# A change to a kernel

A Trainium2 kernel in raw Bass. Each change is traced through the code before it is run; then its result is given, and at the end why.

## The inputs

From the reference program:

~~~python
D_MODEL = 1024
BATCH = 1
SEQ = 1024
DEPTH = 2
DEC_BATCH = 1
DEC_SEQ = 32
PAST_LEN = 512
CHUNK = 64
N_EVEN = (DEPTH + 1) // 2
N_ODD = DEPTH // 2
SSM_WIDTH = D_MODEL // 2
SSM_GROUP = 16
SSM_GROUPS = SSM_WIDTH // SSM_GROUP
SSM_STATE = 64
DT_MIN = 1e-3
DT_MAX = 1e-1
HEAD_DIM = 64
N_HEADS = (D_MODEL // 2) // HEAD_DIM
N_KV_HEADS = 2
GQ = N_HEADS // N_KV_HEADS
WINDOW = 128
WINDOW_CHUNKS = WINDOW // CHUNK
ROPE_THETA = 10000.0
EVEN_IN = SSM_WIDTH + (N_HEADS + 2 * N_KV_HEADS) * HEAD_DIM
CONV_WIDTH = 3
N_MEM = 256
X_HEADS = 4
X_HEAD_DIM = D_MODEL // X_HEADS
D_FF = 2816
EPS = 1e-6
NEG = -1e30
kernel_name = 'hybrid_s5_swa_shortconv_stream_step'
F32 = jnp.float32
~~~

The reference program's inputs, by name, type and shape:

~~~text
x_prompt: float32 [1, 1024, 1024]
x_sample: float32 [1, 32, 1024]
mem_prompt: float32 [1, 256, 1024]
cache_win_k: float32 [1, 1, 128, 2, 64]
cache_win_v: float32 [1, 1, 128, 2, 64]
state_ssm_re: float32 [1, 1, 32, 64]
state_ssm_im: float32 [1, 1, 32, 64]
state_conv_mix: float32 [1, 1, 2, 1024]
state_conv_ffn: float32 [2, 1, 2, 2816]
cache_mem_k: float32 [2, 1, 256, 4, 256]
cache_mem_v: float32 [2, 1, 256, 4, 256]
norm_mix: float32 [2, 1024]
norm_xattn: float32 [2, 1024]
norm_ffn: float32 [2, 1024]
norm_final: float32 [1024]
w_in_even: float32 [1, 1024, 1280]
w_out_even: float32 [1, 1024, 1024]
ssm_a_re: float32 [1, 32, 64]
ssm_a_im: float32 [1, 32, 64]
ssm_log_dt: float32 [1, 32, 64]
ssm_b_re: float32 [1, 32, 64, 16]
ssm_b_im: float32 [1, 32, 64, 16]
ssm_c_re: float32 [1, 32, 16, 64]
ssm_c_im: float32 [1, 32, 16, 64]
ssm_d: float32 [1, 32, 16]
w_glu: float32 [1, 512, 512]
attn_sinks: float32 [1, 8]
w_in_odd: float32 [1, 1024, 3072]
conv_mix_w: float32 [1, 3, 1024]
w_out_odd: float32 [1, 1024, 1024]
xattn_wq: float32 [2, 1024, 1024]
xattn_wkv: float32 [2, 1024, 2048]
xattn_wo: float32 [2, 1024, 1024]
ffn_w_up: float32 [2, 1024, 5632]
ffn_conv_w: float32 [2, 3, 2816]
ffn_w_down: float32 [2, 2816, 1024]
~~~

## The kernel

This version passes the check below. Parts that the changes do not touch are left out, as marked.

~~~python
from contextlib import ExitStack
import numpy as np
import concourse.bass as bass
from concourse import mybir
F32, F32R, I32 = mybir.dt.float32, mybir.dt.float32r, mybir.dt.int32
ALU = mybir.AluOpType
ACT = mybir.ActivationFunctionType
AX = mybir.AxisListType
P = 128
D, KT = 1024, 8
SEQ, DEC = 1024, 32
NCH, CW = 3, 354
TW = NCH * CW
S0 = TW - DEC
F_FF, FT = 2816, 22
NMEM = 256
HEADS = 4
CK, NCK = 8, SEQ // 8
# ... lines 19 to 25 stand in the diff
for _name, _b, _tl in PHASES:
    N0[_name], T0[_name] = _n, _t
    _n, _t = _n + _b, _t + _tl
NBLOCKS, NTILES = _n, _t
NEXT = {a[0]: b[0] for a, b in zip(PHASES, PHASES[1:])}
COLS = {}
# ... lines 32 to 37 left out
NCOL = _c
INP = ["k", "v", "Rk", "u0", "VT", "u1", "u2", "u3", "q0", "q1", "Rq0", "q2", "Rq1", "q3", "Rq2", "Rq3"]
INP_BLOCKS = [x for x in INP if x[0] != "R" and x != "VT"]
class Steps:
    def __init__(self, sem, names):
        self.sem, self.n = sem, len(names)
        self.k = {x: i + 1 for i, x in enumerate(names)}
    def at(self, name, i=0):
        return self.sem, i * self.n + self.k[name]
# ... lines 47 to 55 left out
def build(nc, a):
    with ExitStack() as ctx:
        cursor = [16512]
        def place(name, shape, dt=F32, offset=None):
            size = (4 * int(np.prod(shape[1:])) + 31) // 32 * 32
            if offset is None:
                offset = cursor[0]
                cursor[0] += size
            return nc.alloc_sbuf_tensor_at(name, shape, dt, offset=(offset + 31) // 32 * 32)
        def region(start, limit):
            start = (start + 31) // 32 * 32
            pos = [start]
            def put(name, shape, dt=F32):
                t = place(name, shape, dt, offset=pos[0])
                pos[0] += (4 * int(np.prod(shape[1:])) + 31) // 32 * 32
                assert pos[0] <= limit, (name, pos[0] - limit)
                return t
            return put
        def sem(name):
            return ctx.enter_context(nc.semaphore(name))
        X = place("X", [P, KT, TW])
        xh_off = cursor[0]
        XH = place("XH", [P, KT, TW], F32R)
# ... lines 79 to 90 stand in the diff
        IDENT = place("IDENT", [P, P])
        ONES = place("ONES", [P, P])
        EPSC = place("EPSC", [P, 1])
        RHO8 = place("RHO8", [P, 16])
        SMALL = place("SMALL", [P, 64])
        arena, end = cursor[0], 229344
        put = region(arena, end)
        MR = put("MR", [P, KT, NMEM])
        MH = put("MH", [P, KT, NMEM], F32R)
        ML = put("ML", [P, KT, NMEM], F32R)
# ... lines 101 to 103 left out
        put = region(xh_off, x_end)
        PR, PI = put("PR", [P, 16, 8, 16]), put("PI", [P, 16, 8, 16])
# ... lines 106 to 110 left out
        CR, CI, NCI = put("CR", [P, 16, 16]), put("CI", [P, 16, 16]), put("NCI", [P, 16, 16])
# ... lines 112 to 114 left out
        put = region(hh_off, hh_end)
        ERP, EIP = put("ERP", [P, 16, NCK + 1]), put("EIP", [P, 16, NCK + 1])
        put = region(arena, end)
        UJ = put("UJ", [P, 4, CK, CC])
# ... lines 119 to 147 stand in the diff
        put = region(arena, end)
        SQ = put("SQ", [P, 2, TW])
        XQ = put("XQ", [P, 2, TW])
        KX = put("KX", [P, 2, 2, NMEM])
        VX = put("VX", [P, 2, 2, 2, P])
        PX, PXT, OX = put("PX", [P, 2, NMEM]), put("PXT", [P, 2, 2, P]), put("OX", [P, 2, NMEM])
        NX = put("NX", [P, 3, 4])
        put = region(arena + (2 * 4 * TW + 31) // 32 * 32, end)
# ... lines 156 to 161 left out
        PS = ctx.enter_context(nc.psum_tensor("PS", [P, 8, 512], F32))
        def pset(s):
            return PS[:, 3 * s:3 * s + 3, 0:CW]
        def col(name, j=0, w=1):
            c = COLS[name][0] + j
            return COL[:, c:c + w]
        def tiled(x):
            return x.rearrange("p (c w) -> p c w", c=NCH)
# ... lines 170 to 174 left out
        tile_done = sem("tile_done")
# ... lines 176 to 187 left out
        add = {q: sem(f"add_{q}") for q in ADDS}
        names = []
        for x in INP:
# ... lines 191 to 194 left out
            elif x[0] == "u":
                names += [x, x + "P", x + "S"]
            elif x != "VT":
                names += [x]
        ivec = Steps(sem("inp_vec"), names)
# ... lines 200 to 209 stand in the diff
                        + [s + str(j) for j in four for s in ("sig", "hi")])
        glu_vec = Steps(sem("glu_vec"), ["z"] + [f"bl{j}" for j in four] + [f"gl{j}" for j in four]
                        + [s + str(j) for j in four for s in ("mul", "lo")])
        xv, xa, xp, xld, xz = {}, {}, {}, {}, {}
        for l in (0, 1):
            xv[l] = Steps(sem(f"x{l}_vec"), ["q0", "q1"] + [f"{s}{t}" for k in range(12) for s, t in (
# ... lines 216 to 222 left out
        for l in (0, 1):
            fv[l] = Steps(sem(f"f{l}_vec"), ["gate0", "w0", "st0", "a0", "b0", "c0", "sm0", "hid0", "gate1", "lo0", "w1", "st1",
                                             "a1", "b1", "c1", "sm1", "hid1", "lo1"])
            fa[l] = Steps(sem(f"f{l}_act"), [s + str(e) for e in (0, 1) for s in ("silu", "na", "nb", "hi")])
            fz[l] = sem(f"f{l}_zeroed")
        cv = Steps(sem("c1_vec"), [s + str(e) for e in (0, 1) for s in ("cc", "zc", "w", "st", "a", "b", "c", "cr", "hid", "lo")])
        ca = Steps(sem("c1_act"), [s + str(e) for e in (0, 1) for s in ("na", "nb", "hi")])
        cz = sem("c1_zeroed")
# ... lines 231 to 237 stand in the diff
            def chain(s):
                count = [0]
                def do(ins):
                    count[0] += 1
                    ins.then_inc(s, 1)
                    dv.wait_ge(s, count[0])
                    return count[0]
                do.count = count
                return do
# ... lines 247 to 253 left out
            R = [AS[:, k, :] for k in range(24)]
# ... lines 255 to 261 left out
            def exp(out, x, k, r, p):
# ... lines 263 to 351 left out
            mark["P"] = do(dv.tensor_tensor(PI[:], PI[:], T1[:], ALU.add))
# ... lines 353 to 368 left out
            def last_adds(ph, first_tile, nxt):
                for m in range(KT + 1):
                    if m < KT:
                        dv.wait_ge(tile_done, first_tile + m)
                        dv.wait_ge(add[ph], ADDS[ph] - 2 * KT + m + 1)
                        dv.tensor_tensor(tiled(X[:, m, :]), tiled(X[:, m, :]), pset(m % 2), ALU.add).then_inc(add[ph], 1)
                    if m >= 1 and nxt != "fin":
                        norm_lo(nxt, m - 1)
            dv.wait_ge(kv_copy, 32)
            dv.wait_ge(tile_done, N0["inp"])
# ... lines 379 to 389 left out
            for j, x in enumerate(INP):
                ps = pset(j % 2)
                if x != "VT":
                    dv.wait_ge(tile_done, T0["inp"] + j + 1)
# ... lines 394 to 411 left out
                elif x[0] == "R":
# ... lines 413 to 415 left out
                    dv.tensor_tensor(tiled(dst), ps, tiled(SIN[:]), ALU.mult).then_inc(ivec.sem, 1)
                    dv.wait_ge(*ivec.at(y))
                    dv.tensor_tensor(qr, qr, COS[:], ALU.mult).then_inc(ivec.sem, 1)
                    dv.wait_ge(*ivec.at("cos_" + y))
                    if y == "k":
                        dv.tensor_tensor(KB[:, P:P + SEQ], LNV[:, 0:SEQ], qr[:, 0:SEQ], ALU.add).then_inc(ivec.sem, 1)
# ... lines 422 to 515 stand in the diff
                dv.memset(HH[:, :, SEQ:S0].bitcast(F32), 0.0).then_inc(xz[l], 1)
                dv.memset(HL[:, :, SEQ:S0].bitcast(F32), 0.0).then_inc(xz[l], 1)
                dv.wait_ge(xz[l], 2)
                def head(i, first):
# ... lines 520 to 681 left out
        def _(pe):
# ... lines 683 to 695 left out
            def block_b(n, s, marks, H=HH, L=HL, k0=0):
                pe.wait_ge(w_lo, n + 1)
                for o in range(4):
                    pe.wait_ge(*marks[o])
                    def lhs(k):
                        return (WH[:, s, k * 512 + o * P:k * 512 + (o + 1) * P], WL[:, s, k * 512 + o * P:k * 512 + (o + 1) * P])
                    for k in range(2):
                        wh, wl = lhs(k)
                        for c in range(NCH):
                            mm = mms(PS[:, 3 * (o % 2) + c, 0:CW], wh, wl, chunk(H[:, k0 + k, :], c), chunk(L[:, k0 + k, :], c),
                                     k == 0, k == 1)
                    mm.then_inc(tile_done, 1)
# ... lines 708 to 746 left out
            for q in range(2):
                for t in range(16):
# ... lines 749 to 751 left out
                    mm = pe.matmul(o, PI[r, t].rearrange("p i c -> p (i c)"), NCI[r, t, :], start=False, stop=True, skip_group_check=True)
# ... lines 753 to 756 left out
            for j, x in enumerate(INP):
# ... lines 758 to 760 left out
                if x == "VT":
                    pe.wait_ge(*ivec.at("v"))
                    for t in range(9):
                        w = P if t < 8 else DEC
                        c0 = t * P if t < 8 else S0
                        mm = pe.transpose(PS[0:w, 3 * s + t // 4, (t % 4) * P:(t % 4 + 1) * P], VTT[:, c0:c0 + w], IDENT[:])
                    mm.then_inc(tile_done, 1)
                elif x[0] == "R":
# ... lines 769 to 771 left out
                    for c in range(NCH):
                        mm = pe.matmul(PS[:, 3 * s + c, 0:CW], ROT[:], chunk(QR[:, QSLOT[x[1:]], :], c), start=True, stop=True)
                    mm.then_inc(tile_done, 1)
                else:
                    if j == 0:
                        pe.wait_ge(n_lo["inp"], KT)
                    tile_a(n, n % 2, s)
                    n += 1
# ... lines 780 to 832 stand in the diff
                if g >= 8:
                    pe.wait_ge(ssm_act, g - 7)
                r = slice(64 * q, 64 * q + 64)
# ... lines 836 to 863 stand in the diff
                def head(i, first):
                    for s in (0, 1):
                        pe.wait_ge(w_lo, i * 4 + (n + s + 1))
                        if first:
# ... lines 868 to 879 left out
                    for k in range(12):
                        t = k
                        if t < 9:
# ... lines 883 to 885 left out
                            for d in range(2):
                                mm = pe.matmul(PS[0:nq, t % 2, 0:NMEM], XQ[:, d, c0:c0 + nq], KX[:, st, d, :], start=(d == 0), stop=(d == 1))
# ... lines 888 to 966 left out
                a_tile(n, 0, 0, (add["f0"], 87), wait_x=q)
                a_tile(n + 1, 1, 1, (add["f0"], 88))
# ... lines 969 to 1003 left out
        def _(pool):
# ... lines 1005 to 1016 left out
            def blocks(upto):
                lo, hi = done[0] // 2, upto // 2
                with pool.Fori(lo, hi) as i:
                    for s in (0, 1):
                        lo_block(i * 2 + s, s)
                done[0] = upto
# ... lines 1023 to 1028 stand in the diff
                for b in range(2):
                    for m in range(4):
                        sum_squares(nxt, 4 * b + m)
                    if nxt != "fin":
# ... lines 1033 to 1035 left out
        def _(act):
            def hi_block(n, s):
                act.wait_ge(w_raw[s], (n - s) * 8 + 16)
                act.activation(WH[:, s, :], WR[:, s, :], ACT.Copy).then_inc(w_hi, 1)
            def step(n, s, tiles):
                act.wait_ge(tile_done, tiles)
                hi_block(n + 2, s)
# ... lines 1043 to 1096 left out
            act.dma_start(KB[:, 1152:1280], a["past_k"]).then_inc(mix_ld, 16)
            act.dma_start(VB[:, 9, :], a["past_v"]).then_inc(mix_ld, 16)
            act.wait_ge(ready, 2)
            for m in range(KT):
                norm_tile("inp", m, (x_ld, 16))
# ... lines 1102 to 1108 stand in the diff
                if x == "VT":
                    s = j % 2
                    act.wait_ge(tile_done, T0["inp"] + j + 1)
                    act.wait_ge(zeroed, mark["Z"])
                    act.activation(VB[:, 1:9, :].rearrange("p (b s) c -> p b (s c)", b=2), PS[:, 3 * s:3 * s + 2, :], ACT.Copy).then_inc(iact.sem, 1)
                    act.activation(VB[0:DEC, 10, :], PS[0:DEC, 3 * s + 2, 0:P], ACT.Copy).then_inc(iact.sem, 1)
# ... lines 1115 to 1177 stand in the diff
                act.activation(GY[:, j, S0:TW].rearrange("p (c j) -> p c j", j=CK), UJ[:, j, :, NCK + 1:CC].rearrange("p j c -> p c j"),
# ... lines 1179 to 1184 stand in the diff
                if o:
                    act.wait_ge(*glu_vec.at(f"mul{o - 1}"))
                act.activation(tiled(LNV[:]), pset(o % 2), ACT.Sigmoid).then_inc(glu_act.sem, 1)
# ... lines 1188 to 1194 stand in the diff
                        if whole and m == 6:
                            act.wait_ge(tile_done, whole)
# ... lines 1197 to 1206 stand in the diff
                def loads(h):
                    for st, src in ((0, "memkv"), (1, "smemkv")):
                        act.dma_start(KX[:, st].rearrange("p d m -> p (d m)"), a[src][2 * l][:, bass.ds(h * 512, 512)]).then_inc(xld[l], 16)
                        act.dma_start(VX[:, st].rearrange("p d m e -> p (d m e)"), a[src][2 * l + 1][:, bass.ds(h * 512, 512)]).then_inc(xld[l], 16)
                def head(i, first=False, last=False):
# ... lines 1212 to 1215 left out
                    for k in range(12):
                        t = k
                        if t < 9:
# ... lines 1219 to 1222 left out
                            act.activation(PX[0:nq, t % 2, :], PS[0:nq, t % 2, 0:NMEM], ACT.Exp, bias=NX[0:nq, t % 3, 1:2], scale=1.0 / 16,
                                           accum_out=NX[0:nq, t % 3, 2:3]).then_inc(ac.sem, 1)
# ... lines 1225 to 1322 left out
def _layout(i):
# ... lines 1324 to 1327 left out
    def rows2(w):
        n = w.shape[0]
        return w.reshape(n // 256, 2, P, 2, 512).transpose(0, 3, 2, 1, 4).reshape(-1, P, BLK)
# ... lines 1331 to 1333 left out
    inp = {"k": kblocks(k)[0], "v": kblocks(v)[0]}
    inp.update({f"u{t}": kblocks(u)[t] for t in range(4)})
    inp.update({f"q{t}": kblocks(q)[t] for t in range(4)})
    wg = f["w_glu"][0].reshape(4, P, 2, 256).transpose(2, 1, 0, 3).reshape(2, P, BLK)
    wo = f["w_out_even"][0]
    wo = np.concatenate([wo[:512], wo[512:][pair]])
# ... lines 1340 to 1346 stand in the diff
            aa = a_of(g)
            blocks.append(aa[0])
            if g:
                blocks.extend(down[2 * g - 2:2 * g])
            blocks.extend(aa[1:])
# ... lines 1352 to 1365 left out
    cols = np.zeros((P, NCOL), np.float32)
    def put(name, x):
        c, n = COLS[name]
        cols[:, c:c + n] = x.reshape(P, n)
    for nm, key in (("mix", "norm_mix"), ("x", "norm_xattn"), ("f", "norm_ffn")):
# ... lines 1371 to 1379 left out
    for nm, key in (("a_re", "ssm_a_re"), ("a_im", "ssm_a_im"), ("log_dt", "ssm_log_dt")):
# ... lines 1381 to 1400 left out
    rot = np.zeros((P, P), np.float32)
# ... lines 1402 to 1452 left out
~~~

## The check

Each version is built for the chip and then run in the instruction-level simulator with its race detector on. The run must end, and the outputs must be finite and agree with the reference within bounds. A version can fail by a data race, a semaphore race, a deadlock, NaN or inf, wrong values, a read of memory that it has not written, or a refusal by the build. The simulator fills memory that was never written with NaN and refuses most reads of bytes that still belong to an earlier tile. The race detector takes semaphore waits and drains, with what follows from them, as order. Queue order serves between TensorE's matmuls and transposes, except in the row-tile case below; on another engine it does not order a compute instruction's write after an earlier compute instruction's read, whatever the distance. It also counts as data races, when nothing orders them, two engines on one PSUM bank and 32-partition quadrant, reads included; two matmuls from different row tiles of one tiling mode into one bank and quadrant; and two Pool instructions in which different Q7 cores both read or both write the same 16 partitions, the cores being counted from each operand's start partition. A wait on an engine's compute instruction covers its earlier compute instructions. Most reads of SBUF or PSUM bytes last written under another tensor's name are refused, padding included.

## Change 1, to the kernel above

~~~diff
--- before.py
+++ after.py
@@ -19,7 +19,7 @@
 CC = NCK + 1 + DEC // CK
 NEG = -1e30
 BLK = 1024
-PHASES = [("kv", 32, 32), ("inp", 10, 16), ("glu", 2, 4), ("out", 8, 32), ("x0", 16, 40), ("f0", 66, 132),
+PHASES = [("kv", 32, 32), ("inp", 10, 16), ("outb", 4, 16), ("glu", 2, 4), ("outa", 4, 16), ("x0", 16, 40), ("f0", 66, 132),
           ("c1", 32, 56), ("x1", 16, 40), ("f1", 66, 132)]
 N0, T0 = {}, {}
 _n = _t = 0
@@ -79,12 +79,14 @@
         XL = place("XL", [P, KT, TW], F32R)
         x_end = cursor[0]
         WR = place("WR", [P, 2, BLK])
+        wh_off = cursor[0]
         WH = place("WH", [P, 2, BLK], F32R)
         WL = place("WL", [P, 2, BLK], F32R)
         hh_off = cursor[0]
         HH = place("HH", [P, 2, TW], F32R)
         HL = place("HL", [P, 2, TW], F32R)
         hh_end = cursor[0]
+        rstd_off = cursor[0]
         RSTD = place("RSTD", [P, TW])
         LNV = place("LNV", [P, TW])
         COL = place("COL", [P, NCOL])
@@ -119,29 +121,28 @@
         Q = put("Q", [P, 4, TW])
         KB = put("KB", [P, 1408])
         VB = put("VB", [P, 11, P])
-        SMX = put("SMX", [P, 64])
+        SMX = put("SMX", [P, 2, 64])
         MASK = put("MASK", [P, 3, 256])
         ROT = put("ROT", [P, P])
         VTT = put("VTT", [P, TW])
+        QS = put("QS", [P, 4, P])
+        OS = put("OS", [P, 512])
         put = region(hh_off, hh_end)
         COS, SIN = put("COS", [P, TW]), put("SIN", [P, TW])
         QR = put("QR", [P, 2, TW])
+        UG = place("UG", [P, 32, CC], offset=arena)
+        SB = place("SB", [P, 2, 8, 256], offset=wh_off)
+        PT = place("PT", [P, 8, 2, P], offset=rstd_off)
         put = region(xh_off, x_end)
-        UG = put("UG", [P, 32, CC])
-        bt_off = xh_off + 4 * 32 * CC
-        QS, KS, VS = put("QS", [P, 4, P]), put("KS", [P, 256]), put("VS", [P, 2, P])
-        SB = put("SB", [P, 8, 256])
-        PT = put("PT", [P, 8, 2, P])
-        OS = put("OS", [P, 512])
-        put = region(bt_off, x_end)
         BT = put("BT", [P, 2, 16, P])
         ER, EI = put("ER", [P, 16, NCK + 1]), put("EI", [P, 16, NCK + 1])
         HR, HI = put("HR", [P, 16, CC + 1]), put("HI", [P, 16, CC + 1])
-        CM = place("CM", [P, 2, 16, P], offset=bt_off)
-        TM = place("TM", [P, 32, P], offset=arena)
+        TM = put("TM", [P, 32, P])
+        KS = put("KS", [P, 256])
+        CM = place("CM", [P, 2, 16, P], offset=xh_off)
         TMR = place("TMR", [P, CK, 512], offset=hh_off)
         put = region(hh_off, hh_end)
-        S1, S2 = put("S1", [P, 16, NCK]), put("S2", [P, 16, NCK])
+        S1, S2 = put("S1", [P, 16, NCK + DEC // CK]), put("S2", [P, 16, NCK + DEC // CK])
         GY = place("GY", [P, 4, TW], offset=hh_off)
         put = region(arena + 4 * 4 * CK * CC, end)
         GH, GL = put("GH", [P, 4, TW], F32R), put("GL", [P, 4, TW], F32R)
@@ -200,10 +201,16 @@
         iact = Steps(sem("inp_act"), ["VTa", "VTb"])
         zeroed, tm_made = sem("mixer_zeroed"), sem("tm_made")
         mix_ld, uj_out, ug_in = sem("mix_loads"), sem("u_to_dram"), sem("u_by_group")
-        att_act = Steps(sem("att_act"), ["QS", "KS", "VS"] + [f"exp{h}" for h in range(8)] + ["esink", "PTa", "PTb", "YB"])
-        att_vec = Steps(sem("att_vec"), ["s0", "s1", "s2", "s3", "max", "maxs", "neg", "ds", "sum", "rec", "PTc", "PTd", "OS"])
-        att_pe = Steps(sem("att_pe"), ["S", "PTa", "PTb", "PTc", "PTd", "PV", "OT"])
-        ssm_ld, cm_ld, ssm_pe, ssm_vec, ssm_act = (sem("ssm_" + x) for x in ("loads", "cm_load", "pe", "vec", "act"))
+        aa_act = Steps(sem("scores_act"), ["QS", "KS"] + [f"exp{h}" for h in range(8)] + ["esink"])
+        aa_vec = Steps(sem("scores_vec"), ["s0", "s1", "s2", "s3", "max", "maxs", "neg", "ds"])
+        aa_pe = Steps(sem("scores_pe"), ["S"])
+        ab_act = Steps(sem("values_act"), ["PTa", "PTb", "YB"])
+        ab_vec = Steps(sem("values_vec"), ["sum", "rec", "PTc", "PTd", "OS"])
+        ab_pe = Steps(sem("values_pe"), ["PTa", "PTb", "PTc", "PTd", "PV", "OT"])
+        ssm_ld, cm_ld = sem("ssm_loads"), sem("ssm_cm_load")
+        ssm_v, ssm_copy = sem("ssm_v"), sem("ssm_v_copied")
+        ssm_rot, ssm_scan = sem("ssm_rotation"), sem("ssm_scan")
+        ssm_y, ssm_act = sem("ssm_y"), sem("ssm_y_copied")
         y_out, y_in, small_out = sem("y_to_dram"), sem("y_back"), sem("new_state_out")
         four = range(4)
         glu_act = Steps(sem("glu_act"), [f"bh{j}" for j in four] + [s + str(j) for j in four for s in ("gp", "gs", "gh")]
@@ -231,7 +238,7 @@
         st_out = {q: sem(f"{q}_state_out") for q in ("f0", "c1", "f1")}
         outs = sem("outputs")
         fin = sem("fin_y")
-        mark = {}
+        mark = {"H": 26, "S": 30}
         block = ctx.enter_context(nc.Block())
         @block.vector
         def _(dv):
@@ -422,94 +429,87 @@
                         dv.tensor_tensor(KB[:, 1280:1312], LNV[:, S0:TW], qr[:, S0:TW], ALU.add).then_inc(ivec.sem, 1)
                     else:
                         dv.tensor_tensor(dst, dst, qr, ALU.add).then_inc(ivec.sem, 1)
-            def att_tile(i, nq, kind):
-                dv.wait_ge(*att_pe.at("S", i))
-                for b in range(4):
-                    dv.scalar_tensor_tensor(out=SB[0:nq, 2 * b:2 * b + 2, :], in0=PS[0:nq, b, :].rearrange("p (h k) -> p h k", h=2),
-                                            scalar=0.125, in1=MASK[0:nq, kind, :].unsqueeze(1).to_broadcast([nq, 2, 256]),
-                                            op0=ALU.mult, op1=ALU.add).then_inc(att_vec.sem, 1)
-                dv.wait_ge(*att_vec.at("s3", i))
-                dv.tensor_reduce(SMX[0:nq, 0:8], SB[0:nq], AX.X, ALU.max).then_inc(att_vec.sem, 1)
-                dv.wait_ge(*att_vec.at("max", i))
-                dv.tensor_tensor(SMX[0:nq, 0:8], SMX[0:nq, 0:8], col("sink", 0, 8)[0:nq], ALU.max).then_inc(att_vec.sem, 1)
-                dv.wait_ge(*att_vec.at("maxs", i))
-                dv.tensor_scalar(SMX[0:nq, 8:16], SMX[0:nq, 0:8], -1.0, None, ALU.mult).then_inc(att_vec.sem, 1)
-                dv.tensor_tensor(SMX[0:nq, 40:48], col("sink", 0, 8)[0:nq], SMX[0:nq, 0:8], ALU.subtract).then_inc(att_vec.sem, 1)
-                dv.wait_ge(*att_act.at("esink", i))
-                dv.tensor_tensor(SMX[0:nq, 32:40], SMX[0:nq, 16:24], SMX[0:nq, 24:32], ALU.add).then_inc(att_vec.sem, 1)
-                dv.wait_ge(*att_vec.at("sum", i))
-                dv.reciprocal(SMX[0:nq, 48:56], SMX[0:nq, 32:40]).then_inc(att_vec.sem, 1)
-                for b, nm in ((2, "PTc"), (3, "PTd")):
-                    dv.wait_ge(*att_pe.at(nm, i))
-                    dv.tensor_copy(PT[:, 2 * b:2 * b + 2, :, 0:nq],
-                                   PS[:, 4 + b, :].rearrange("p (h k q) -> p h k q", h=2, k=2)[:, :, :, 0:nq]).then_inc(att_vec.sem, 1)
-                dv.wait_ge(*att_pe.at("PV", i))
-                dv.wait_ge(*att_vec.at("rec", i))
-                dv.tensor_tensor(OS[0:nq, :].rearrange("p (j g d) -> p j g d", j=4, g=2), PS[0:nq, 0, :].rearrange("p (j g d) -> p j g d", j=4, g=2),
-                                 SMX[0:nq, 48:56].rearrange("p (g j) -> p j g", g=2).unsqueeze(3).to_broadcast([nq, 4, 2, 64]),
-                                 ALU.mult).then_inc(att_vec.sem, 1)
-            att_tile(0, P, 0)
-            with dv.Fori(1, 8) as i:
-                att_tile(i, P, 1)
-            att_tile(8, DEC, 2)
-            dv.wait_ge(*att_act.at("YB", 8))
-            dv.wait_ge(ssm_ld, 64)
-            do = chain(ssm_vec)
-            do(dv.memset(HR[:, :, 0], 0.0))
-            do(dv.memset(HI[:, :, 0], 0.0))
+            def att(k, s, nq=P, kind=1, values=True, scores=True):
+                j, z, nj = k - 1, 1 - s, P
+                if scores:
+                    dv.wait_ge(*aa_pe.at("S", k))
+                    if not (isinstance(k, int) and k < 2):
+                        dv.wait_ge(*ab_pe.at("PTd", k - 2))
+                    for b in range(4):
+                        dv.scalar_tensor_tensor(out=SB[0:nq, s, 2 * b:2 * b + 2, :], in0=PS[0:nq, b, :].rearrange("p (h k) -> p h k", h=2),
+                                                scalar=0.125, in1=MASK[0:nq, kind, :].unsqueeze(1).to_broadcast([nq, 2, 256]),
+                                                op0=ALU.mult, op1=ALU.add).then_inc(aa_vec.sem, 1)
+                if values:
+                    nj = P if scores else DEC
+                    dv.wait_ge(*aa_act.at("esink", j))
+                    dv.tensor_tensor(SMX[0:nj, z, 32:40], SMX[0:nj, z, 16:24], SMX[0:nj, z, 24:32], ALU.add).then_inc(ab_vec.sem, 1)
+                    dv.wait_ge(*ab_vec.at("sum", j))
+                    dv.reciprocal(SMX[0:nj, z, 48:56], SMX[0:nj, z, 32:40]).then_inc(ab_vec.sem, 1)
+                    for b, nm in ((2, "PTc"), (3, "PTd")):
+                        dv.wait_ge(*ab_pe.at(nm, j))
+                        dv.tensor_copy(PT[:, 2 * b:2 * b + 2, :, 0:nj],
+                                       PS[:, 2 + b, :].rearrange("p (h k q) -> p h k q", h=2, k=2)[:, :, :, 0:nj]).then_inc(ab_vec.sem, 1)
+                if scores:
+                    dv.wait_ge(*aa_vec.at("s3", k))
+                    dv.tensor_reduce(SMX[0:nq, s, 0:8], SB[0:nq, s], AX.X, ALU.max).then_inc(aa_vec.sem, 1)
+                    dv.wait_ge(*aa_vec.at("max", k))
+                    dv.tensor_tensor(SMX[0:nq, s, 0:8], SMX[0:nq, s, 0:8], col("sink", 0, 8)[0:nq], ALU.max).then_inc(aa_vec.sem, 1)
+                    dv.wait_ge(*aa_vec.at("maxs", k))
+                    dv.tensor_scalar(SMX[0:nq, s, 8:16], SMX[0:nq, s, 0:8], -1.0, None, ALU.mult).then_inc(aa_vec.sem, 1)
+                    dv.tensor_tensor(SMX[0:nq, s, 40:48], col("sink", 0, 8)[0:nq], SMX[0:nq, s, 0:8], ALU.subtract).then_inc(aa_vec.sem, 1)
+                if values:
+                    dv.wait_ge(*ab_pe.at("PV", j))
+                    dv.wait_ge(*ab_vec.at("rec", j))
+                    dv.tensor_tensor(OS[0:nj, :].rearrange("p (j g d) -> p j g d", j=4, g=2), PS[0:nj, 6, :].rearrange("p (j g d) -> p j g d", j=4, g=2),
+                                     SMX[0:nj, z, 48:56].rearrange("p (g j) -> p j g", g=2).unsqueeze(3).to_broadcast([nj, 4, 2, 64]),
+                                     ALU.mult).then_inc(ab_vec.sem, 1)
+            att(0, 0, kind=0, values=False)
+            att(1, 1)
+            dv.memset(HR[:, :, 0], 0.0).then_inc(ssm_scan, 1)
+            dv.memset(HI[:, :, 0], 0.0).then_inc(ssm_scan, 1)
             for k in range(32):
-                dv.wait_ge(ssm_pe, k + 1)
-                dv.tensor_copy((HR, HI)[k % 2][:, k // 2, 1:CC + 1], PS[:, k % 8, 0:CC]).then_inc(ssm_vec, 1)
-            do.count[0] += 32
-            dv.wait_ge(ssm_vec, do.count[0])
-            dv.wait_ge(tm_made, 1)
-            mult, plus, sub = ALU.mult, ALU.add, ALU.subtract
+                dv.wait_ge(ssm_v, k + 1)
+                dv.tensor_copy((HR, HI)[k % 2][:, k // 2, 1:CC + 1], PS[:, 4 + k % 4, 0:CC]).then_inc(ssm_copy, 1)
+            with dv.Fori(1, 3) as i:
+                att(i * 2, 0)
+                att(i * 2 + 1, 1)
+            dv.wait_ge(ssm_rot, 12)
             for lo, w, init in ((1, NCK, None), (NCK + 2, DEC // CK, ("h0_re", "h0_im"))):
-                hr, hi = HR[:, :, lo:lo + w], HI[:, :, lo:lo + w]
-                er, ei = ER[:, :, 1:w + 1], EI[:, :, 1:w + 1]
-                s1, s2 = S1[:, :, 0:w], S2[:, :, 0:w]
-                do(dv.tensor_tensor(s1, er, hr, mult))
-                do(dv.tensor_tensor(s2, ei, hi, mult))
-                do(dv.tensor_tensor(s1, s1, s2, plus))
-                do(dv.tensor_tensor(s2, er, hi, mult))
-                do(dv.tensor_tensor(hr, ei, hr, mult))
-                do(dv.tensor_tensor(s2, s2, hr, sub))
                 for t in range(16):
                     for s, h, nm in ((S1, HR, 0), (S2, HI, 1)):
-                        dv.tensor_tensor_scan(h[:, t, lo:lo + w], RHO8[:, t:t + 1].to_broadcast([P, w]), s[:, t, 0:w],
-                                              col(init[nm], t) if init else 0.0, mult, plus).then_inc(ssm_vec, 1)
-                do.count[0] += 32
-                dv.wait_ge(ssm_vec, do.count[0])
-                do(dv.tensor_tensor(s1, er, hr, mult))
-                do(dv.tensor_tensor(s2, ei, hi, mult))
-                do(dv.tensor_tensor(hi, er, hi, mult))
-                do(dv.tensor_tensor(hr, ei, hr, mult))
-                do(dv.tensor_tensor(hi, hi, hr, plus))
-                do(dv.tensor_tensor(hr, s1, s2, sub))
-            do(dv.tensor_copy(HR[:, :, NCK + 1], col("h0_re", 0, 16)))
-            mark["H"] = do(dv.tensor_copy(HI[:, :, NCK + 1], col("h0_im", 0, 16)))
-            for k, (h, c) in enumerate(((HR, NCK), (HI, NCK), (HR, CC), (HI, CC))):
-                mark["S"] = do(dv.tensor_copy(SMALL[:, 16 * k:16 * k + 16], h[:, :, c]))
+                        dv.tensor_tensor_scan(h[:, t, lo:lo + w], RHO8[:, t:t + 1].to_broadcast([P, w]), s[:, t, 0 if init is None else NCK:][:, 0:w],
+                                              col(init[nm], t) if init else 0.0, ALU.mult, ALU.add).then_inc(ssm_scan, 1)
+            att(6, 0)
+            att(7, 1)
+            att(8, 0, nq=DEC, kind=2)
+            att(9, 1, scores=False)
+            dv.wait_ge(*ab_act.at("YB", 8))
+            dv.wait_ge(ssm_rot, mark["H"])
             dv.memset(GY[:, :, SEQ:S0], 0.0).then_inc(glu_vec.sem, 1)
             for j in range(4):
                 dv.wait_ge(*glu_act.at(f"bh{j}"))
-                dv.tensor_tensor(XL[:, 4 + j, :], Q[:, j, :], XH[:, 4 + j, :].bitcast(F32), ALU.subtract).then_inc(glu_vec.sem, 1)
-            for j in range(4):
-                dv.wait_ge(*glu_act.at(f"gh{j}"))
-                dv.tensor_tensor(GL[:, j, :], GY[:, j, :], GH[:, j, :].bitcast(F32), ALU.subtract).then_inc(glu_vec.sem, 1)
+                dv.tensor_tensor(XL[:, j, :], Q[:, j, :], XH[:, j, :].bitcast(F32), ALU.subtract).then_inc(glu_vec.sem, 1)
+            def out_add(c, tile):
+                m = c % KT
+                dv.wait_ge(tile_done, tile)
+                if c >= KT:
+                    dv.wait_ge(add["out"], c - KT + 1)
+                dv.tensor_tensor(tiled(X[:, m, :]), tiled(X[:, m, :]), pset(m % 2), ALU.add).then_inc(add["out"], 1)
+            for c in range(16):
+                out_add(c, T0["outb"] + c + 1)
+                if c in (8, 10, 12, 14):
+                    j = (c - 8) // 2
+                    dv.wait_ge(*glu_act.at(f"gh{j}"))
+                    dv.tensor_tensor(GL[:, j, :], GY[:, j, :], GH[:, j, :].bitcast(F32), ALU.subtract).then_inc(glu_vec.sem, 1)
             for j in range(4):
                 dv.wait_ge(*glu_act.at(f"sig{j}"))
                 dv.wait_ge(*glu_vec.at(f"gl{j}"))
                 dv.tensor_tensor(GY[:, j, :], GY[:, j, :], LNV[:], ALU.mult).then_inc(glu_vec.sem, 1)
                 dv.wait_ge(*glu_act.at(f"hi{j}"))
-                dv.tensor_tensor(XL[:, j, :], GY[:, j, :], XH[:, j, :].bitcast(F32), ALU.subtract).then_inc(glu_vec.sem, 1)
-            for g in range(3):
-                for m in range(KT):
-                    dv.wait_ge(tile_done, T0["out"] + 8 * g + m + 1)
-                    if g:
-                        dv.wait_ge(add["out"], 8 * g - 7 + m)
-                    dv.tensor_tensor(tiled(X[:, m, :]), tiled(X[:, m, :]), pset(m % 2), ALU.add).then_inc(add["out"], 1)
-            last_adds("out", T0["out"] + 25, "x0")
+                dv.tensor_tensor(XL[:, 4 + j, :], GY[:, j, :], XH[:, 4 + j, :].bitcast(F32), ALU.subtract).then_inc(glu_vec.sem, 1)
+            for c in range(16, 24):
+                out_add(c, T0["outa"] + c - 15)
+            last_adds("out", T0["outa"] + 9, "x0")
             def cross(l, prev, nxt):
                 q, v, ac, te = f"x{l}", xv[l], xa[l], xp[l]
                 t0 = T0[q]
@@ -780,53 +780,74 @@
                     if j == 0:
                         norm_total("inp")
             pe.wait_ge(*ivec.at("rot_q3"))
-            def att_tile(i, nq, first=False):
-                pe.wait_ge(*att_act.at("VS", i))
-                if not first:
-                    pe.wait_ge(*att_act.at("YB", i - 1))
-                for g in range(2):
-                    r = slice(64 * g, 64 * g + 64)
-                    for j in range(4):
-                        mm = pe.matmul(PS[0:nq, 2 * g + j // 2, (j % 2) * 256:(j % 2) * 256 + 256], QS[r, j, 0:nq], KS[r, :],
-                                       start=True, stop=True)
-                mm.then_inc(att_pe.sem, 1)
-                pe.wait_ge(*att_act.at("exp7", i))
+            def att(k, s, nq=P, values=True, scores=True, vb=None):
+                j, z, nj = k - 1, 1 - s, P if scores else DEC
+                if scores:
+                    pe.wait_ge(*aa_act.at("KS", k))
+                    if not (isinstance(k, int) and k == 0):
+                        pe.wait_ge(*aa_vec.at("s3", j))
+                    for g in range(2):
+                        r = slice(64 * g, 64 * g + 64)
+                        for h in range(4):
+                            mm = pe.matmul(PS[0:nq, 2 * g + h // 2, (h % 2) * 256:(h % 2) * 256 + 256], QS[r, h, 0:nq], KS[r],
+                                           start=True, stop=True)
+                    mm.then_inc(aa_pe.sem, 1)
+                if not values:
+                    return
+                pe.wait_ge(*aa_act.at("exp7", j))
                 for b in range(4):
+                    if b >= 2:
+                        pe.wait_ge(*ab_act.at(("PTa", "PTb")[b - 2], j))
+                        pe.nop(nofuse=True)
                     for h in (2 * b, 2 * b + 1):
                         for kt in range(2):
-                            mm = pe.transpose(PS[:, 4 + b, ((h % 2) * 2 + kt) * P:((h % 2) * 2 + kt) * P + nq],
-                                              SB[0:nq, h, kt * P:(kt + 1) * P], IDENT[0:nq, 0:nq])
-                    mm.then_inc(att_pe.sem, 1)
-                pe.wait_ge(*att_vec.at("PTd", i))
-                pe.wait_ge(*att_act.at("PTb", i))
+                            mm = pe.transpose(PS[:, 4 + b % 2, ((h % 2) * 2 + kt) * P:((h % 2) * 2 + kt) * P + nj],
+                                              SB[0:nj, z, h, kt * P:(kt + 1) * P], IDENT[0:nj, 0:nj])
+                    mm.then_inc(ab_pe.sem, 1)
+                pe.wait_ge(*ab_vec.at("PTd", j))
                 for h in range(8):
                     for kt in range(2):
-                        mm = pe.matmul(PS[0:nq, 0, (h % 4) * P + (h // 4) * 64:(h % 4) * P + (h // 4) * 64 + 64], PT[:, h, kt, 0:nq], VS[:, kt, (h // 4) * 64:(h // 4) * 64 + 64],
+                        o = (h % 4) * P + (h // 4) * 64
+                        mm = pe.matmul(PS[0:nj, 6, o:o + 64], PT[:, h, kt, 0:nj], vb(kt, slice((h // 4) * 64, (h // 4) * 64 + 64)),
                                        start=(kt == 0), stop=(kt == 1), skip_group_check=True)
-                mm.then_inc(att_pe.sem, 1)
-                pe.wait_ge(*att_vec.at("OS", i))
-                for j in range(4):
-                    mm = pe.transpose(PS[:, 1, j * P:j * P + nq], OS[0:nq, j * P:(j + 1) * P], IDENT[0:nq, 0:nq])
-                mm.then_inc(att_pe.sem, 1)
-            att_tile(0, P, True)
-            with pe.Fori(1, 8) as i:
-                att_tile(i, P)
-            att_tile(8, DEC)
-            pe.wait_ge(*att_act.at("YB", 8))
+                mm.then_inc(ab_pe.sem, 1)
+                pe.wait_ge(*ab_vec.at("OS", j))
+                if not (isinstance(k, int) and k == 1):
+                    pe.wait_ge(*ab_act.at("YB", k - 2))
+                pe.nop(nofuse=True)
+                for c in range(4):
+                    mm = pe.transpose(PS[:, 7, c * P:c * P + nj], OS[0:nj, c * P:(c + 1) * P], IDENT[0:nj, 0:nj])
+                mm.then_inc(ab_pe.sem, 1)
+            def values(k):
+                if isinstance(k, int):
+                    return lambda kt, d: VB[:, k + kt, d]
+                return lambda kt, d: VB[:, bass.ds(k + kt, 1), d].rearrange("p o d -> p (o d)")
+            att(0, 0, values=False)
+            att(1, 1, vb=values(0))
             pe.wait_ge(ssm_ld, 64)
             pe.wait_ge(ug_in, 128)
+            pe.wait_ge(*ab_act.at("YB", 0))
             for t in range(16):
                 for ri in range(2):
                     k = 2 * t + ri
-                    b = k % 8
-                    if k >= 8:
-                        pe.wait_ge(ssm_vec, k - 5)
+                    if k >= 4:
+                        pe.wait_ge(ssm_copy, k - 3)
                     for q in range(2):
-                        mm = pe.matmul(PS[64 * q:64 * q + 64, b, 0:CC], BT[:, ri, t, 64 * q:64 * q + 64], UG[:, 2 * t + q, :],
+                        mm = pe.matmul(PS[64 * q:64 * q + 64, 4 + k % 4, 0:CC], BT[:, ri, t, 64 * q:64 * q + 64], UG[:, 2 * t + q, :],
                                        start=True, stop=True)
-                    mm.then_inc(ssm_pe, 1)
-            pe.wait_ge(ssm_vec, mark["H"])
+                    mm.then_inc(ssm_v, 1)
+            pe.wait_ge(ssm_copy, 32)
+            with pe.Fori(1, 3) as i:
+                att(i * 2, 0, vb=values(i * 2 - 1))
+                att(i * 2 + 1, 1, vb=values(i * 2))
+            att(6, 0, vb=values(5))
+            att(7, 1, vb=values(6))
+            att(8, 0, nq=DEC, vb=values(7))
+            att(9, 1, scores=False, vb=values(9))
+            pe.wait_ge(ssm_rot, mark["H"])
             pe.wait_ge(cm_ld, 16)
+            pe.wait_ge(tm_made, 1)
+            pe.wait_ge(*ab_act.at("YB", 8))
             for g in range(32):
                 t, q = g // 2, g % 2
                 b = g % 8
@@ -836,28 +857,30 @@
                 o = PS[:, b, 0:CC]
                 pe.matmul(o, TM[:, g, :], UG[:, g, :], start=True, stop=False)
                 pe.matmul(o, CM[r, 0, t, :], HR[r, t, 0:CC], start=False, stop=False)
-                pe.matmul(o, CM[r, 1, t, :], HI[r, t, 0:CC], start=False, stop=True).then_inc(ssm_pe, 1)
+                pe.matmul(o, CM[r, 1, t, :], HI[r, t, 0:CC], start=False, stop=True).then_inc(ssm_y, 1)
             pe.wait_ge(ssm_act, 32)
+            pe.wait_ge(*glu_vec.at("bl3"))
+            n = N0["outb"]
+            for b in range(4):
+                block_b(n + b, b % 2, [(add["out"], max(4 * b + o - 1, 1)) if 4 * b + o >= 2 else (ssm_act, 32) for o in range(4)],
+                        H=XH, L=XL, k0=2 * (b // 2))
             n = N0["glu"]
             for o in range(4):
                 s = o // 2
                 if o == 0:
                     pe.wait_ge(*glu_vec.at("gl3"))
-                if o >= 2:
+                if o < 2:
+                    pe.wait_ge(add["out"], 15 + o)
+                else:
                     pe.wait_ge(*glu_act.at(f"sig{o - 2}"))
                 tile_a(n + s, s, o % 2, kt=4, H=GH, L=GL,
                        lhs=lambda k: (WH[:, s, k * 256 + (o % 2) * P:k * 256 + (o % 2) * P + P],
                                       WL[:, s, k * 256 + (o % 2) * P:k * 256 + (o % 2) * P + P]))
-            n = N0["out"]
+            n = N0["outa"]
             pe.wait_ge(*glu_vec.at("lo3"))
-            for g in range(4):
-                for b in range(2):
-                    marks = []
-                    for o in range(4):
-                        c = 8 * g + 4 * b + o
-                        marks.append(glu_act.at(f"sig{2 + c}") if c < 2 else (add["out"], c - 1))
-                    block_b(n, n % 2, marks, H=XH, L=XL, k0=2 * g)
-                    n += 1
+            for b in range(4):
+                block_b(n + b, b % 2, [(add["out"], 16 + 4 * b + o - 1) if 4 * b + o >= 2 else glu_act.at(f"sig{2 + o}") for o in range(4)],
+                        H=XH, L=XL, k0=4 + 2 * (b // 2))
             def cross(l):
                 q = f"x{l}"
                 n = N0[q]
@@ -1023,6 +1046,41 @@
             blocks(N0["inp"] + 2)
             for m in range(KT):
                 sum_squares("inp", m)
+            blocks(N0["outb"])
+            def do(ins):
+                rot[0] += 1
+                ins.then_inc(ssm_rot, 1)
+                pool.wait_ge(ssm_rot, rot[0])
+            rot = [0]
+            segments = ((1, NCK, 0), (NCK + 2, DEC // CK, NCK))
+            pool.wait_ge(tm_made, 1)
+            pool.wait_ge(ssm_copy, 32)
+            for lo, w, so in segments:
+                hr, hi = HR[:, :, lo:lo + w], HI[:, :, lo:lo + w]
+                er, ei = ER[:, :, 1:w + 1], EI[:, :, 1:w + 1]
+                s1, s2 = S1[:, :, so:so + w], S2[:, :, so:so + w]
+                do(pool.tensor_tensor(s1, er, hr, ALU.mult))
+                do(pool.tensor_tensor(s2, ei, hi, ALU.mult))
+                do(pool.tensor_tensor(s1, s1, s2, ALU.add))
+                do(pool.tensor_tensor(s2, er, hi, ALU.mult))
+                do(pool.tensor_tensor(hr, ei, hr, ALU.mult))
+                do(pool.tensor_tensor(s2, s2, hr, ALU.subtract))
+            pool.wait_ge(ssm_scan, 66)
+            for lo, w, so in segments:
+                hr, hi = HR[:, :, lo:lo + w], HI[:, :, lo:lo + w]
+                er, ei = ER[:, :, 1:w + 1], EI[:, :, 1:w + 1]
+                s1, s2 = S1[:, :, so:so + w], S2[:, :, so:so + w]
+                do(pool.tensor_tensor(s1, er, hr, ALU.mult))
+                do(pool.tensor_tensor(s2, ei, hi, ALU.mult))
+                do(pool.tensor_tensor(hi, er, hi, ALU.mult))
+                do(pool.tensor_tensor(hr, ei, hr, ALU.mult))
+                do(pool.tensor_tensor(hi, hi, hr, ALU.add))
+                do(pool.tensor_tensor(hr, s1, s2, ALU.subtract))
+            do(pool.tensor_copy(HR[:, :, NCK + 1], col("h0_re", 0, 16)))
+            do(pool.tensor_copy(HI[:, :, NCK + 1], col("h0_im", 0, 16)))
+            for k, (h, c) in enumerate(((HR, NCK), (HI, NCK), (HR, CC), (HI, CC))):
+                do(pool.tensor_copy(SMALL[:, 16 * k:16 * k + 16], h[:, :, c]))
+            assert rot[0] == mark["S"]
             for ph, nxt in (("out", "x0"), ("x0", "f0"), ("f0", "c1"), ("c1", "x1"), ("x1", "f1"), ("f1", "fin")):
                 start = N0[nxt] if nxt != "fin" else NBLOCKS
                 blocks(start)
@@ -1102,7 +1160,8 @@
             n = N0["inp"]
             for j, x in enumerate(INP):
                 if x in INP_BLOCKS:
-                    step(n, n % 2, T0["inp"] + j + 1)
+                    if n < N0["outb"] - 2:
+                        step(n, n % 2, T0["inp"] + j + 1)
                     n += 1
                 if j == 0:
                     rstd("inp")
@@ -1115,63 +1174,84 @@
                 if x == "q1":
                     act.wait_ge(*ivec.at("u3S"))
                     act.dma_start(a["uj"].rearrange("(t g) c j k -> (g c) t (j k)", g=8), UJ[:].rearrange("p t j c -> p t (j c)")).then_inc(uj_out, 16)
+                if x == "q2":
+                    act.wait_ge(uj_out, 16)
+                    for r in range(CK):
+                        act.dma_start(UG[16 * (7 - r):16 * (7 - r) + 16, :, :],
+                                      a["uj"].rearrange("g c j k -> j c g k")[r]).then_inc(ug_in, 16)
             act.wait_ge(*ivec.at("rot_q3"))
             act.wait_ge(*iact.at("VTb"))
             act.dma_start(a["k_new"][:, 0:P], KB[:, 1024:1152]).then_inc(small_out, 16)
             act.dma_start(a["k_new"][:, P:P + DEC], KB[:, 1280:1312]).then_inc(small_out, 16)
             act.dma_start(a["v_new"][:, 0:P], VTT[:, SEQ - P:SEQ]).then_inc(small_out, 16)
             act.dma_start(a["v_new"][:, P:P + DEC], VTT[:, S0:TW]).then_inc(small_out, 16)
-            act.wait_ge(uj_out, 16)
-            act.wait_ge(tile_done, T0["glu"])
-            for j in range(CK):
-                act.dma_start(UG[16 * (7 - j):16 * (7 - j) + 16, :, :],
-                              a["uj"].rearrange("g c j k -> j c g k")[j]).then_inc(ug_in, 16)
-            def att_tile(i, nq, qc, kc, vb, first=False):
-                if not first:
-                    act.wait_ge(*att_act.at("YB", i - 1))
-                    act.nop(nofuse=True)
-                act.activation(QS[:, :, 0:nq], qc, ACT.Copy).then_inc(att_act.sem, 1)
-                act.activation(KS[:], kc, ACT.Copy).then_inc(att_act.sem, 1)
-                act.activation(VS[:], vb, ACT.Copy).then_inc(att_act.sem, 1)
-                act.wait_ge(*att_vec.at("ds", i))
-                for h in range(8):
-                    act.activation(SB[0:nq, h, :], SB[0:nq, h, :], ACT.Exp, bias=SMX[0:nq, 8 + h:9 + h],
-                                   accum_out=SMX[0:nq, 16 + h:17 + h]).then_inc(att_act.sem, 1)
-                act.activation(SMX[0:nq, 24:32], SMX[0:nq, 40:48], ACT.Exp).then_inc(att_act.sem, 1)
-                for b, nm in enumerate(("PTa", "PTb")):
-                    act.wait_ge(*att_pe.at(nm, i))
-                    act.activation(PT[:, 2 * b:2 * b + 2, :, 0:nq], PS[:, 4 + b, :].rearrange("p (h k q) -> p h k q", h=2, k=2)[:, :, :, 0:nq],
-                                   ACT.Copy).then_inc(att_act.sem, 1)
-                act.wait_ge(*att_pe.at("OT", i))
-                act.nop(nofuse=True)
-                act.activation(qc, PS[:, 1, :].rearrange("p (j q) -> p j q", j=4)[:, :, 0:nq], ACT.Copy).then_inc(att_act.sem, 1)
-            att_tile(0, P, Q[:, :, 0:P], KB[:, 0:256], VB[:, 0:2, :], True)
-            with act.Fori(1, 8) as i:
-                att_tile(i, P, Q[:, :, bass.ds(i * P, P)], KB[:, bass.ds(i * P, 256)], VB[:, bass.ds(i, 2), :])
-            att_tile(8, DEC, Q[:, :, S0:TW], KB[:, 1152:1408], VB[:, 9:11, :])
-            act.wait_ge(*att_act.at("YB", 8))
-            act.wait_ge(small_out, 64)
+            act.wait_ge(tile_done, T0["outb"])
             for t, nm in ((BT, "bt"), (ER, "er"), (EI, "ei"), (TMR, "tm")):
                 act.dma_start(t[:], a[nm]).then_inc(ssm_ld, 16)
+            def queries(k, nq=P):
+                cols = slice(S0, TW) if isinstance(k, int) and k == 8 else slice(k * P, k * P + P) if isinstance(k, int) else bass.ds(k * P, P)
+                return Q[:, :, cols]
+            def stage(k, nq=P):
+                if not (isinstance(k, int) and k == 0):
+                    act.wait_ge(*aa_pe.at("S", k - 1))
+                    act.nop(nofuse=True)
+                act.activation(QS[:, :, 0:nq], queries(k), ACT.Copy).then_inc(aa_act.sem, 1)
+                act.activation(KS[:], KB[:, 1152:1408] if nq < P else KB[:, k * P:k * P + 256] if isinstance(k, int) else KB[:, bass.ds(k * P, 256)],
+                               ACT.Copy).then_inc(aa_act.sem, 1)
+            def att(k, s, nq=P, values=True, scores=True, then=P):
+                j, z, nj = k - 1, 1 - s, P if scores else DEC
+                if values:
+                    for b, nm in enumerate(("PTa", "PTb")):
+                        act.wait_ge(*ab_pe.at(nm, j))
+                        act.activation(PT[:, 2 * b:2 * b + 2, :, 0:nj], PS[:, 4 + b, :].rearrange("p (h k q) -> p h k q", h=2, k=2)[:, :, :, 0:nj],
+                                       ACT.Copy).then_inc(ab_act.sem, 1)
+                if then:
+                    stage(k + 1, then)
+                if scores:
+                    act.wait_ge(*aa_vec.at("ds", k))
+                    for h in range(8):
+                        act.activation(SB[0:nq, s, h, :], SB[0:nq, s, h, :], ACT.Exp, bias=SMX[0:nq, s, 8 + h:9 + h],
+                                       accum_out=SMX[0:nq, s, 16 + h:17 + h]).then_inc(aa_act.sem, 1)
+                    act.activation(SMX[0:nq, s, 24:32], SMX[0:nq, s, 40:48], ACT.Exp).then_inc(aa_act.sem, 1)
+                if values:
+                    act.wait_ge(*ab_pe.at("OT", j))
+                    act.nop(nofuse=True)
+                    act.activation(Q[:, :, S0:TW] if not scores else queries(j), PS[:, 7, :].rearrange("p (j q) -> p j q", j=4)[:, :, 0:nj],
+                                   ACT.Copy).then_inc(ab_act.sem, 1)
+            stage(0)
+            att(0, 0, values=False)
+            att(1, 1)
             act.wait_ge(ssm_ld, 64)
             act.activation(TM[:].rearrange("p g (j h) -> p j g h", j=CK), TMR[:].rearrange("p j (g h) -> p j g h", g=32),
                            ACT.Copy).then_inc(tm_made, 1)
-            act.wait_ge(ssm_pe, 32)
+            act.wait_ge(ssm_v, 32)
             act.dma_start(CM[:].rearrange("p r t m -> p r (t m)"), a["cm"]).then_inc(cm_ld, 16)
+            with act.Fori(1, 3) as i:
+                att(i * 2, 0)
+                att(i * 2 + 1, 1)
+            att(6, 0)
+            att(7, 1, then=DEC)
+            att(8, 0, nq=DEC, then=0)
+            att(9, 1, scores=False, then=0)
+            act.wait_ge(small_out, 64)
+            act.wait_ge(*ab_pe.at("PTd", 8))
+            for s in (0, 1):
+                hi_block(N0["outb"] + s, s)
             for g in range(32):
-                act.wait_ge(ssm_pe, 33 + g)
+                act.wait_ge(ssm_y, 1 + g)
                 act.activation(UG[:, g, :], PS[:, g % 8, 0:CC], ACT.Copy).then_inc(ssm_act, 1)
             act.wait_ge(ssm_act, 32)
             for j in range(CK):
                 act.dma_start(a["yj"].rearrange("g c j k -> j c g k")[j], UG[16 * j:16 * j + 16, :, :]).then_inc(y_out, 16)
-            act.wait_ge(ssm_vec, mark["S"])
+            for j in range(4):
+                act.activation(XH[:, j, :], Q[:, j, :], ACT.Copy).then_inc(glu_act.sem, 1)
+            act.wait_ge(ssm_rot, mark["S"])
             act.dma_start(a["ssm_new"], SMALL[:]).then_inc(small_out, 16)
             act.wait_ge(y_out, 16 * CK)
             act.dma_start(UJ[:].rearrange("p t j c -> p t (j c)"), a["yj"].rearrange("(t g) c j k -> (g c) t (j k)", g=8)).then_inc(y_in, 16)
-            for j in range(4):
-                act.activation(XH[:, 4 + j, :], Q[:, j, :], ACT.Copy).then_inc(glu_act.sem, 1)
             act.wait_ge(*glu_vec.at("bl3"))
             act.wait_ge(y_in, 16)
+            n = N0["outb"]
             for j in range(4):
                 act.activation(GY[:, j, 0:SEQ].rearrange("p (c j) -> p c j", j=CK), UJ[:, j, :, 0:NCK].rearrange("p j c -> p c j"),
                                ACT.Gelu_apprx_tanh).then_inc(glu_act.sem, 1)
@@ -1179,6 +1259,10 @@
                                ACT.Gelu_apprx_tanh).then_inc(glu_act.sem, 1)
                 act.wait_ge(*glu_act.at(f"gs{j}"))
                 act.activation(GH[:, j, :], GY[:, j, :], ACT.Copy).then_inc(glu_act.sem, 1)
+                if j % 2:
+                    step(n + j // 2, j // 2, T0["outb"] + 4 * (j // 2) + 4)
+            for b in (2, 3):
+                step(n + b, b % 2, T0["outb"] + 4 * b + 4)
             n = N0["glu"]
             for o in range(4):
                 act.wait_ge(tile_done, T0["glu"] + o + 1)
@@ -1188,7 +1272,7 @@
                 if o % 2:
                     step(n + o // 2, o // 2, T0["glu"] + o + 1)
                 act.wait_ge(*glu_vec.at(f"mul{o}"))
-                act.activation(XH[:, o, :], GY[:, o, :], ACT.Copy).then_inc(glu_act.sem, 1)
+                act.activation(XH[:, 4 + o, :], GY[:, o, :], ACT.Copy).then_inc(glu_act.sem, 1)
             def last_norm(ph, n, t, nxt, whole=None):
                 for b in range(2):
                     for m in range(4 * b, 4 * b + 4):
@@ -1197,10 +1281,10 @@
                         norm_tile(nxt, m, (add[ph], ADDS[ph] - KT + m + 1))
                     if nxt != "fin":
                         step(n + b, b, t + 4 * b + 4)
-            n, t = N0["out"], T0["out"]
-            for b in range(6):
+            n, t = N0["outa"], T0["outa"]
+            for b in range(2):
                 step(n + b, b % 2, t + 4 * b + 4)
-            last_norm("out", n + 6, t + 24, "x0", whole=T0["x0"])
+            last_norm("out", n + 2, t + 8, "x0", whole=T0["x0"])
             def cross(l, nxt):
                 q, v, ac, te = f"x{l}", xv[l], xa[l], xp[l]
                 n, t0 = N0[q], T0[q]
@@ -1340,7 +1424,8 @@
     blocks = []
     for l in (0, 1):
         blocks += list(kblocks(f["xattn_wkv"][l]))
-    blocks += [inp[x] for x in INP_BLOCKS] + list(wg) + list(rows2(wo))
+    wo = list(rows2(wo))
+    blocks += [inp[x] for x in INP_BLOCKS] + wo[4:] + list(wg) + wo[:4]
     def skewed(a_of, na, down, groups):
         down = list(rows2(down))
         for g in range(groups):
~~~

### Trace

1. Hunks, in order.
- PHASES: "out" splits into "outb" (4 blocks, 16 tiles) before glu and "outa" after it.
- Placement: SMX gets two slots; QS and OS move to the arena; UG goes to arena, SB (2 slots) to wh_off, PT to rstd_off; BT, ER, EI, HR, HI, TM, KS sit from xh_off, CM also at xh_off; S1/S2 are widened to 132.
- Semaphores: attention splits into aa_*/ab_*; SSM into ssm_v, ssm_copy, ssm_rot, ssm_scan, ssm_y. mark = {"H": 26, "S": 30}.
- Vector: pipelined `att`, scans only, outb adds, XL halves swapped.
- PE: pipelined `att`, V on banks 4-7, outb/glu/outa.
- Pool: takes the rotations, the h0 copies and the SMALL copies.
- Act: UG loads earlier, staged `att`, the `bh` copies moved, weight steps re-split.
- Host: block order wo[4:], wg, wo[:4].

2. Space from xh_off. XH+XL = 2·33984 = 67968 B. BT 16384, ER+EI 16512, HR+HI 17152, TM 16384, KS 1024: 67456, which fits. Offsets: ER 16384, EI 24640, HR 32896, HI 41472, TM 50048, KS 66432.
Arena: UJ 17024, Q 16992, KB 5632, VB 5632, SMX 512, MASK 3072, ROT 512, VTT 4256, QS 2048, OS 2048 = 57728. X through LNV end at 168576, fixed constants add 1376, leaving 59392 minus COL. NCOL is left out, so the total cannot be closed; it fits up to 416 columns.
SB is 16384 = WH+WL. PT is 8192 ≤ 8512. S1+S2 is 16896 ≤ 17024.

3. Does UG land on live UJ? Both are 17024 B at arena. The Act queue waits `act.wait_ge(uj_out, 16)` before the eight loads, and uj_out followed `u3S`. The eight loads cover all 128 partitions under the name UG, and PE waits `ug_in, 128`. Closed by those two waits.

4. Do BT/ER/EI/TMR overwrite inp operands? Act waits `tile_done, T0["outb"]`, so every inp matmul is finished, and `rot_q3` covers the COS/SIN readers. S1/S2 cover TMR: Pool waits `tm_made, 1`, after Act's read of TMR. Nothing open there.

5. Attention by hand. k=0: Act stages QS/KS, PE writes banks 0-3, Vector fills SB slot 0 and makes max/neg/ds, Act does the exps. k=1: PE scores wait `s3` at 0; the transposes use banks 4, 5, then 4, 5 again after PTa/PTb; PV goes to bank 6 after PTd; OT goes to bank 7.
k=4 inside the Fori: Vector waits PTd of 2 before rewriting slot 0, and PE waits YB of 2 before bank 7. KS and QS are rewritten only after `S` of k-1. PTa(j) comes after PV(j-1) in PE order, and the Trainium skill states that matmuls complete in program order, so PT is free. k=9 has scores=False: nj=32, values(9), Q S0:TW.
Is there a cycle? Act's PTa(j) needs PE transposes, which need exp7(j), issued by Act one call earlier; Vector's ds(k) needs PTd(j), which needs PTb(j), issued by Act before its ds wait. No cycle.

6. V on banks 4-7. PE waits YB 0, so OT 0 is read out, and OS 0 preceded it. Reuse waits `ssm_copy, k - 3`: k=4 waits 1, k=31 waits 28. Then `ssm_copy, 32` precedes the next attention use. The banks stay separate.

7. Rotation counts. The first loop makes 2·6 = 12; Vector waits `ssm_rot, 12`. Scans: 2 memsets + 64 = 66, which Pool waits for. The second loop reaches 24, the h0 copies 26 = H, the SMALL copies 30 = S. Each Pool instruction waits for its own increment. The constants agree.

8. PE's Y pass waits `ssm_rot, mark["H"]`, i.e. 26, then reads TM, CM, HR and HI. Act drains it to `ssm_act, 32`. So after ssm_act 32, PE is finished with HR/HI, and Pool's first 26 instructions are done. Instructions 27-30 are not covered by that chain:
`do(pool.tensor_copy(SMALL[:, 16 * k:16 * k + 16], h[:, :, c]))` reads HR, HI, HR, HI.

9. Who next overwrites HR? Vector writes `XL[:, j, :]`, j=0..3, at bytes 33984 to 50976 from xh_off; HR spans 32896 to 41472 and HI 41472 to 50048. XL[:, 0] covers 33984-38232, inside HR; its columns 128 and 133 for most t lie there, and they are exactly what SMALL reads.
Is that write after S? Its waits are `ssm_rot, mark["H"]` (26) and `glu_act.at(f"bh{j}")`. Act issues bh0-bh3 *before* `act.wait_ge(ssm_rot, mark["S"])`; the removed code had them after the corresponding S wait. Act's earlier waits (ssm_y 32, PTd 8, small_out 64, w_raw in hi_block) give no 30.
YB 8 gives none; PE meets the w_lo increments that Pool makes after the copies only in its outb blocks, which bl3 precedes, and SP's loads that wait for them reach Act only in steps behind its own bl3 wait. No chain remains from Pool's 27-30 to Vector's XL writes: an unordered read and write of the same SBUF bytes on two engines.

10. The XH copies by Act cover 0-16992: CM and the start of ER. CM was read by the Y matmuls; ER was last read by Pool instruction 24 or earlier. Ordered through H and ssm_y. GY's memset over S1/S2 likewise follows 26.

11. Remaining schedule. outb tile c waits add c-1, i.e. tile c-2, of the same pset. GL0-3 sit at c=8..14, after gh0-3; Act's step at j=1 needs tile 4, at j=3 tile 8, neither behind GL. glu waits add 15 and 16; outa starts after sig2/sig3, then add 16+c-1. Vector's `last_adds` begins at T0["outa"]+9. Slot parity holds: N0 is 42, 46, 48, 52, all even.

12. Host order: wo[4:] are rows 512 onward (attention), matching XH[:, 0:4] with k0 = 0, 2; wo[:4] match XH[:, 4:8]. Values stay right.

13. Ranking. No certain build or deadlock fault appears in the printed lines; COL's size is the unseen remainder. The XL write against Pool's SMALL reads lacks any order, which a detector working from waits reports whatever the timing. Forecast: a data race over HR/HI, met at the XL split after the attention copies.

Verdict before the run: it fails with a data race (chance of passing: 6 in 100).

### Result

The version failed with a data race.

~~~text
RaceCondition: Single-core race (core 0)
WRITE(XL_51) without proper synchronization with prior op READ(HR_109) which is Pool instruction #98, but this WRITE is only synchronized with Pool instructions through #97.
Prior Instruction I-11257 :  PL TensorCopy wait:S[ssm_rotation]>=26 out=[dt.float32@SMALL_64_set:[[64, 128], [1, 16]]] in=[dt.float32@HR_109_set+128:[[2144, 128], [134, 16]]]  update:S[ssm_rotation]++1
Current Instruction I-987 : DVE TensorTensor wait:S[glu_act]>=1 out=[dt.float32r@XL_51_set:[[8496, 128], [1, 1062]]] in=[dt.float32@Q_91_set:[[4248, 128], [1, 1062]], dt.float32@XH_50_set:[[8496, 128], [1, 1062]]] op=AluOpType.subtract  update:S[glu_vec]++1
~~~

## Trying a fix

Steps 8 and 9 found it: Vector's I-987 writes `XL[:, 0]` over HR, ordered only through Pool #97, while Pool #98, I-11257, still copies HR to SMALL. Vector's own `ssm_rot` wait must reach `mark["S"]`, which also covers the three later SMALL copies.

~~~diff
--- before.py
+++ after.py
@@ -485,5 +485,5 @@
             att(9, 1, scores=False)
             dv.wait_ge(*ab_act.at("YB", 8))
-            dv.wait_ge(ssm_rot, mark["H"])
+            dv.wait_ge(ssm_rot, mark["S"])
             dv.memset(GY[:, :, SEQ:S0], 0.0).then_inc(glu_vec.sem, 1)
             for j in range(4):
~~~

At 30 all four SMALL copies have completed, so no `XL[:, j]` write can meet a read of HR or HI. Pool reaches 30 after `ssm_scan` 66, which Vector has issued by then, so no cycle arises. `XH[:, 4 + o]`, which also touches HR, already follows Act's wait for S. What remains is a fault later in the split out and glu phases that the early stop hid; their printed counts and weight slots agree. Chance of passing: 85 in 100.

The patched version passed the check.

The run confirms that Vector's wait for `mark["S"]` cures the race and brings no deadlock in the simulator; the patched version was not run on a chip. The wait also stands before the `GY` memset, which does not need the `SMALL` copies: Pool's instruction 24 is the last to read `S1` and `S2`. Act's wait for S, moved before its `bh` copies, would be another place to mend.

## Why change 1 failed

The rule is the check's: only semaphore waits and drains, with what follows from them, order two engines here. The old kernel ran the copies on Vector itself through `do`, which waits after each, and its `bh` copies followed Act's `mark["S"]` wait.

The Trainium skill calls unsynchronised access by independent engines a real hazard, so a chip could lose final state in `ssm_new`. That was not run. The 32 groups of Y matmuls stand between Pool's instruction 26 and the write, but they order nothing against instructions 27 to 30.

The trace in hindsight. The forecast was right. Step 9 decided it, with step 8's split of Pool's instructions at 26.

False, step 9: "its columns 128 and 133 for most t lie there". With a row of 536 bytes, `XL[:, 0]` covers those columns for t = 2 to 8, seven of 16; the overlap stands.

Steps 2 and 13 left `COL`'s size open; the run reached the simulator, so the arena fits. Step 9's remark on `w_lo` and `w_raw` rested on left-out lines; the message agrees. The patched version settles the deadlock, order and value doubts for the simulator. No second fault showed.

To carry over. When trailing reads move to another engine, recount which semaphore value covers the last of them, and check that the next writer of those aliased bytes is ordered after that value, by its own wait or through a chain of waits, and not only after an earlier mark.
